# A change to a kernel

A Trainium2 kernel in Tile. Each change is traced through the code before it is run; then its result is given, and at the end why.

## The inputs

From the reference program:

~~~python
D_MODEL = 2048
BATCH = 1
SEQ = 256
DEPTH = 1
GRID_W = 64
NA_HEADS = 8
NA_HEAD_DIM = 128
NA_WIN_ROWS = 8
NA_WIN_COLS = 16
NA_WIDTH = NA_HEADS * NA_HEAD_DIM
MLA_HEADS = 8
MLA_Q_RANK = 512
MLA_KV_RANK = 512
MLA_NOPE_DIM = 128
MLA_ROPE_DIM = 64
MLA_V_DIM = 128
MLA_QK_DIM = MLA_NOPE_DIM + MLA_ROPE_DIM
MLA_WIDTH = MLA_HEADS * MLA_V_DIM
ROPE_THETA = 10000.0
Q_BLOCK = 128
D_FF = 5632
PL_DIM = 256
NORM_EPS = 1e-6
NEG_INF = -1e30
IN_SIZES = (NA_WIDTH, NA_WIDTH, NA_WIDTH, MLA_Q_RANK, MLA_KV_RANK, MLA_ROPE_DIM, D_MODEL, D_MODEL)
N_IN = NA_WIDTH * 3 + MLA_Q_RANK + MLA_KV_RANK + MLA_ROPE_DIM + 2 * D_MODEL
kernel_name = "hybrid_na2d_mla_macaron_encoder"
_first_inputs = setup_inputs
_narrow_inputs = setup_inputs
~~~

The reference program's inputs, by name, type and shape:

~~~text
x: float32 [1, 256, 2048]
p: float32 [1, 1, 256, 256]
ffn1_norm: float32 [1, 2048]
ffn1_w_gate: float32 [1, 2048, 5632]
ffn1_w_up: float32 [1, 2048, 5632]
ffn1_w_down: float32 [1, 5632, 2048]
mix_norm: float32 [1, 2048]
w_in: float32 [1, 2048, 8256]
q_a_norm: float32 [1, 512]
w_uq: float32 [1, 512, 1536]
kv_a_norm: float32 [1, 512]
w_ukv: float32 [1, 512, 2048]
na_rpb: float32 [1, 8, 15, 31]
w_branch_a: float32 [1, 1024, 2048]
w_branch_b: float32 [1, 1024, 2048]
w_out: float32 [1, 2048, 2048]
ffn2_norm: float32 [1, 2048]
ffn2_w_gate: float32 [1, 2048, 5632]
ffn2_w_up: float32 [1, 2048, 5632]
ffn2_w_down: float32 [1, 5632, 2048]
pl_norm: float32 [1, 2048]
w_pl: float32 [1, 256, 2048]
w_pl_gate: float32 [1, 2048, 2048]
final_norm: float32 [2048]
~~~

## The kernel

This version passes the check below.

~~~python
from contextlib import ExitStack
import concourse.bass as bass
import concourse.tile as tile
from concourse import mybir
from concourse._compat import with_exitstack
F32 = mybir.dt.float32
F32R = mybir.dt.float32r
I32 = mybir.dt.int32
AF = mybir.ActivationFunctionType
ALU = mybir.AluOpType
AX = mybir.AxisListType
P = 128
T = 256
D = 2048
FF = 5632
NC_FF = FF // 512
EPS = 1e-6
PARTS = ((0, 4), (4, 8), (8, 11))
SEVEN = {2, 4, 6}
MLA_SCALE = 192 ** -0.5
NA_SCALE = 128 ** -0.5
@with_exitstack
def encoder_kernel(ctx, tc, x, p, ffn1_norm, ffn1_w_gate, ffn1_w_up, ffn1_w_down, mix_norm, w_in,
                   q_a_norm, w_uq, kv_a_norm, w_ukv, na_rpb, w_branch_a, w_branch_b, w_out,
                   ffn2_norm, ffn2_w_gate, ffn2_w_up, ffn2_w_down, pl_norm, w_pl, w_pl_gate,
                   final_norm, rope_cos, rope_sin, out):
    nc = tc.nc
    ctx.enter_context(tc.manual_schedule())
    cst = ctx.enter_context(tc.tile_pool(name="cst", bufs=1))
    act = ctx.enter_context(tc.tile_pool(name="act", bufs=1))
    mem = ctx.enter_context(tc.tile_pool(name="mem", bufs=1))
    tmp = ctx.enter_context(tc.tile_pool(name="tmp", bufs=2))
    psum = ctx.enter_context(tc.tile_pool(name="psum", bufs=1, space=bass.MemoryType.PSUM))
    V, S, G, PE = nc.vector, nc.scalar, nc.gpsimd, nc.tensor
    count = [0]
    def nm(s):
        count[0] += 1
        return f"{s}_{count[0]}"
    XPLACE = [("X0", 0), ("X0", 1), ("X2", 0), ("X3", 0), ("X4", 0), ("X3", 1), ("X6", 0), ("X7", 0)]
    HPLACE = [("H0", 0), ("H0", 1), ("H1", 0), ("H4", 0), ("H2", 0), ("H4", 1), ("H3", 0), ("H5", 0)]
    SLOT = ["X6", "X7", "H0", "H1", "H2", "W4", "W5", "H3", "H4", "H5", "Z"]
    def piece(tag, shape, dt=F32):
        return mem.tile(shape, dt, tag=tag, name=nm(tag))
    def slot(i, shape, dt=F32):
        return piece(SLOT[i], shape, dt)
    seven_on = [False]
    turn = {"acc": 0, "side": 0, "raw": 0}
    def psum_tile(i):
        return psum.tile([P, 512], F32, tag=f"B{i}", name=nm(f"B{i}"))
    def bank():
        turn["side"] += 1
        if seven_on[0]:
            return psum_tile((1, 2, 0)[turn["side"] % 3])
        return psum_tile(4 + turn["side"] % 4)
    def acc_bank():
        turn["acc"] += 1
        return psum_tile((turn["acc"] - 1) % 4)
    def raw_piece(shape):
        turn["raw"] += 1
        return piece(f"R{turn['raw'] % 3}", shape)
    grans = []
    tasks = {}
    step = [0]
    free = [f"W{i}" for i in range(6)]
    def at(d, fn):
        tasks.setdefault(step[0] + d, []).append(fn)
    def split(hi, lo, r):
        S.copy(hi, r)
        V.tensor_tensor(out=lo, in0=r, in1=hi.bitcast(F32), op=ALU.subtract)
    def triple(o, x, hi, lo, start, stop):
        xh, xl = x
        PE.matmul(o, xl, hi, start=start, stop=False)
        PE.matmul(o, xh, hi, start=False, stop=False)
        PE.matmul(o, xh, lo, start=False, stop=stop)
    class Unit:
        def __init__(self, src, K, N, xop, evac, by_token=False, xtile=None):
            self.src, self.K, self.N, self.xop, self.evac, self.by_token = src, K, N, xop, evac, by_token
            self.xtile = xtile or (lambda kt, t: tuple(a[:, t * P:t * P + P] for a in xop(kt)))
            self.per = 1024 // N
            self.load = 2 * self.per if N == 512 else self.per
            self.raw = self.ps = None
            self.kept = []
            self.early = not grans
            if self.early:
                self.load = 2
            for k0 in range(0, K, self.per):
                grans.append(Granule(self, k0, min(self.per, K - k0)))
    class Granule:
        pool = 4
        def __init__(self, u, k0, nk):
            self.u, self.k0, self.nk = u, k0, nk
            self.apart = u.by_token and k0 // nk > 3
            self.need = 0 if self.apart else 1
            self.tags = []
        def conv(self):
            u, k0, nk = self.u, self.k0, self.nk
            if k0 % u.load == 0:
                n = min(u.load, u.K - k0)
                if u.early and k0 < 12:
                    if k0 % 4 == 0:
                        u.space = piece(f"H{k0 // 4}", [P, 4, u.N])
                    u.raw = u.space[:, k0 % 4:k0 % 4 + 2, :]
                else:
                    u.raw = raw_piece([P, n, u.N])
                nc.sync.dma_start(u.raw, u.src(k0, n))
            r = u.raw[:, k0 % u.load:k0 % u.load + nk, :]
            both = slot(k0 // nk, [P, 2, nk, u.N], F32R) if self.apart else \
                piece(self.tags[0], [P, 2, nk, u.N], F32R)
            self.hi, self.lo = both[:, 0], both[:, 1]
            split(self.hi, self.lo, r)
        def matmuls(self):
            u, k0, nk, hi, lo = self.u, self.k0, self.nk, self.hi, self.lo
            if k0 == 0:
                u.ps = [acc_bank() for _ in range(2 if u.N == 512 else 1)]
            ps = u.ps
            for k in range(nk):
                kt = k0 + k
                if u.N < 512:
                    xh, xl = u.xop(kt)
                    o = ps[0][0:u.N, 0:T]
                    PE.matmul(o, hi[:, k, :], xl, start=(kt == 0), stop=False)
                    PE.matmul(o, hi[:, k, :], xh, start=False, stop=False)
                    PE.matmul(o, lo[:, k, :], xh, start=False, stop=(kt == u.K - 1))
                    continue
                one = u.by_token and kt >= 4
                for t in range(1 if one else 2):
                    triple(ps[t], u.xtile(kt, t), hi[:, k, :], lo[:, k, :], kt == 0, kt == u.K - 1)
                if one:
                    u.kept.append((kt, hi[:, k, :], lo[:, k, :]))
            if k0 + nk == u.K:
                if not u.by_token:
                    u.evac(ps)
                    return
                u.evac(ps, 0)
                for kt, a, b in u.kept:
                    triple(ps[1], u.xtile(kt, 1), a, b, False, kt == u.K - 1)
                u.evac(ps, 1)
    def unit(*a, **k):
        Unit(*a, **k)
    class Block:
        def __init__(self, srcs, form, n, done):
            self.srcs, self.form, self.done = srcs, form, done
            self.q = {}
            self.begun = set()
            self.last = max(i for i in SEVEN if i < n)
            for i in range(n):
                if i in SEVEN:
                    grans.append(SevenA(self, i))
                    grans.append(SevenB(self, i))
                else:
                    grans.append(Plain(self, i, i == n - 1))
        def early(self):
            q = self.q
            self.u, self.v = tmps("t")
            self.w, self.c = tmps("pt")
            S.copy(self.u, q[1])
            V.tensor_tensor(out=self.w, in0=q[6], in1=self.u, op=ALU.add)
            V.tensor_tensor(out=self.v, in0=q[7], in1=self.w, op=ALU.add)
            V.tensor_tensor(out=self.c, in0=q[5], in1=self.v, op=ALU.subtract)
            V.tensor_tensor(out=self.w, in0=q[5], in1=self.w, op=ALU.subtract)
        def late(self):
            q = self.q
            def first():
                V.tensor_tensor(out=self.u, in0=q[2], in1=self.u, op=ALU.add)
                V.tensor_tensor(out=self.v, in0=q[4], in1=self.v, op=ALU.add)
            def rest():
                V.tensor_tensor(out=self.c, in0=q[8], in1=self.c, op=ALU.add)
                V.tensor_tensor(out=self.w, in0=q[3], in1=self.w, op=ALU.add)
                self.done(self.u, self.w, self.v, self.c)
            return first, rest
        def load(self, i, raw):
            for w in range(2):
                d = raw[:, 2 * w:2 * w + 2, :]
                nc.sync.dma_start(d if w == 0 else d[:, ::-1, :], self.srcs[w](2 * i, 2))
        def add(self, n, x, hi, lo, stop):
            if n not in self.q:
                self.q[n] = psum_tile({1: 0, 6: 1, 7: 2, 3: 3, 2: 4, 4: 5, 5: 6, 8: 7}[n])
            triple(self.q[n], x, hi, lo, n not in self.begun, stop)
            self.begun.add(n)
    class Pair:
        pool, need = 6, 2
        def __init__(self, blk, i, end=False):
            self.blk, self.i, self.end, self.tags = blk, i, end, []
        def hilo(self, n):
            self.hi = piece(self.tags[0], [P, n, 512], F32R)
            self.lo = piece(self.tags[1], [P, n, 512], F32R)
    raws = {}
    class Plain(Pair):
        def conv(self):
            raw = raw_piece([P, 4, 512])
            self.blk.load(self.i, raw)
            self.hilo(4)
            split(self.hi, self.lo, raw)
        def matmuls(self):
            b, hi, lo = self.blk, self.hi, self.lo
            seven_on[0] = True
            f = b.form(self.i)
            for n, ws, fs in ((2, (0, 1), (1, 2)), (4, (0, 1), (0, 3)), (8, (3, 2), (0, 3)), (3, (3, 2), (1, 2))):
                for k in range(2):
                    b.add(n, f(fs[k]), hi[:, ws[k], :], lo[:, ws[k], :], self.end and k == 1)
            if self.end:
                return b.late()
    class SevenA(Pair):
        def conv(self):
            raw = raw_piece([P, 4, 512])
            raws[id(self.blk), self.i] = raw
            self.blk.load(self.i, raw)
            self.hilo(3)
            split(self.hi, self.lo, raw[:, 0:3, :])
            V.tensor_tensor(out=raw[:, 0:4:3, :], in0=raw[:, 0:3:2, :],
                            in1=raw[:, 3:4, :].to_broadcast([P, 2, 512]), op=ALU.add)
            V.tensor_tensor(out=raw[:, 2, :], in0=raw[:, 0, :], in1=raw[:, 2, :], op=ALU.add)
            V.tensor_tensor(out=raw[:, 1, :], in0=raw[:, 2, :], in1=raw[:, 1, :], op=ALU.add)
        def matmuls(self):
            b, hi, lo = self.blk, self.hi, self.lo
            seven_on[0] = True
            f = b.form(self.i)
            for n, w, x in ((1, 0, 1), (2, 1, 2), (3, 2, 6)):
                b.add(n, f(x), hi[:, w, :], lo[:, w, :], n == 1 and self.i == b.last)
    class SevenB(Pair):
        def conv(self):
            raw = raws.pop((id(self.blk), self.i))
            self.hilo(4)
            split(self.hi[:, 0:4:3, :], self.lo[:, 0:4:3, :], raw[:, 0:4:3, :])
            split(self.hi[:, 1:3, :], self.lo[:, 1:3, :], raw[:, 1:3, :])
        def matmuls(self):
            b, hi, lo = self.blk, self.hi, self.lo
            f = b.form(self.i)
            for n, w, x in ((5, 0, 4), (7, 3, 7), (4, 1, 3), (6, 2, 5)):
                b.add(n, f(x), hi[:, w, :], lo[:, w, :], n in (5, 6, 7) and self.i == b.last)
            if self.i == b.last:
                at(1, b.early)
    def rows(w, c0, N=512):
        def src(k0, nk):
            return w[k0 * P:(k0 + nk) * P, c0:c0 + N].rearrange("(k p) n -> p k n", p=P)
        return src
    ident = cst.tile([P, P], F32, name="ident")
    G.memset(ident, 1.0)
    G.affine_select(out=ident, in_=ident, pattern=[[1, P]], compare_op=ALU.is_equal,
                    fill=0.0, base=0, channel_multiplier=-1)
    grow = cst.tile([72, P], F32, name="grow")
    warm = cst.tile([P, 1], F32, name="warm")
    S.activation(warm, ident[:, 0:1], AF.Sigmoid)
    h = act.tile([P, 2, D], F32, name="h")
    xr = x[0].rearrange("(t p) d -> p t d", p=P)
    nc.sync.dma_start(h[:, :, 0:256], xr[:, :, 0:256])
    off = 0
    gcol = {}
    for nme, g in (("ffn1", ffn1_norm), ("mix", mix_norm), ("ffn2", ffn2_norm), ("pl", pl_norm),
                   ("qa", q_a_norm), ("kva", kv_a_norm)):
        n = g.shape[-1] // P
        (S if off == 0 else G).dma_start(grow[off:off + n, :], g[0].rearrange("(k p) -> k p", p=P))
        gcol[nme] = off
        off += n
    cosT = cst.tile([P, 2, 32], F32, name="cosT")
    sinT = cst.tile([P, 2, 32], F32, name="sinT")
    G.dma_start(cosT, rope_cos.rearrange("(t p) d -> p t d", p=P))
    G.dma_start(sinT, rope_sin.rearrange("(t p) d -> p t d", p=P))
    gT = cst.tile([P, 72], F32, name="gT")
    def gains(a, b):
        gps = bank()
        PE.transpose(gps[:, 0:b], grow[0:b, :], ident[0:b, 0:b])
        V.tensor_copy(gT[:, a:b], gps[:, a:b])
    xT = {}
    def split_bank(ps, dst, j, gc):
        hi = dst[:, 0, 2 * j:2 * j + 2, :]
        lo = dst[:, 1, 2 * j:2 * j + 2, :]
        if gc is None:
            S.copy(hi, ps.rearrange("p (k t) -> p k t", k=2))
            V.tensor_tensor(out=lo, in0=ps.rearrange("p (k t) -> p k t", k=2), in1=hi.bitcast(F32), op=ALU.subtract)
            return
        for k in range(2):
            g = gT[:, gc + 2 * j + k:gc + 2 * j + k + 1]
            S.activation(hi[:, k, :], ps[:, k * T:k * T + T], AF.Copy, scale=g)
        for k in range(2):
            g = gT[:, gc + 2 * j + k:gc + 2 * j + k + 1]
            pk = ps[:, k * T:k * T + T]
            V.scalar_tensor_tensor(out=lo[:, k, :], in0=pk, scalar=g, in1=hi[:, k, :].bitcast(F32),
                                   op0=ALU.mult, op1=ALU.subtract)
    def transpose_chunk(srcs, dst, gc=None, js=(0, 1)):
        for j in js:
            ps = bank()
            for k in range(2):
                for t in range(2):
                    PE.transpose(ps[:, k * T + t * P:k * T + t * P + P],
                                 srcs[t][:, (2 * j + k) * P:(2 * j + k + 1) * P], ident)
            split_bank(ps, dst, j, gc)
    def new_xT(n, gname, js=(0, 1)):
        if 0 in js:
            xT[n] = piece(("X0", "X2", "X3", "X4")[n], [P, 2, 4, T], F32R)
        transpose_chunk([h[:, t, n * 512:n * 512 + 512] for t in range(2)], xT[n], gcol[gname] + 4 * n, js)
    forms = {}
    def sums(a, o):
        def both(out, x, y, op):
            V.tensor_tensor(out=out, in0=x, in1=y, op=op)
        both(o[:, 0, :], a[:, 0, :], a[:, 3, :], ALU.subtract)
        both(o[:, 3, :], a[:, 1, :], a[:, 0, :], ALU.subtract)
        both(o[:, 1, :], o[:, 0, :], a[:, 1, :], ALU.subtract)
        both(o[:, 2, :], a[:, 2, :], o[:, 1, :], ALU.add)
    def plain_tiles(src, i):
        ps = bank()
        for j, (k, t) in enumerate(((0, 1), (0, 0), (1, 0), (1, 1))):
            PE.transpose(ps[:, j * P:j * P + P], src(t, 2 * i + k), ident)
        return ps
    def h_tile(t, kt):
        return h[:, t, kt * P:kt * P + P]
    shared = {}
    def place(where, i):
        tag, half = where[i]
        if i in SEVEN:
            return piece(tag, [P, 2, 8, P], F32R)
        if half == 0:
            shared[tag] = piece(tag, [P, 2, 2, 4, P], F32R)
        return shared[tag][:, half]
    def scaled(o, ps, gc):
        if gc is None:
            S.copy(o, ps)
            return
        for k in range(2):
            S.activation(o[:, k * T:k * T + T], ps[:, k * T:k * T + T], AF.Copy, scale=gT[:, gc + k:gc + k + 1])
    def plain_form(f, ps, gc):
        hi, lo = [f[:, b, 0:4, :].rearrange("p a b -> p (a b)") for b in range(2)]
        scaled(hi, ps, gc)
        if gc is None:
            V.tensor_tensor(out=lo, in0=ps, in1=hi.bitcast(F32), op=ALU.subtract)
            return
        for k in range(2):
            c = slice(k * T, k * T + T)
            V.scalar_tensor_tensor(out=lo[:, c], in0=ps[:, c], scalar=gT[:, gc + k:gc + k + 1],
                                   in1=hi[:, c].bitcast(F32), op0=ALU.mult, op1=ALU.subtract)
    def make_form(where, i, j, src, gc=None):
        ps = plain_tiles(src, j)
        f = place(where, i)
        if i not in SEVEN:
            plain_form(f, ps, gc)
            return f
        z = piece("Z", [P, 8, P])
        scaled(z[:, 0:4, :].rearrange("p a b -> p (a b)"), ps, gc)
        sums(z[:, 0:4, :], z[:, 4:8, :])
        split(f[:, 0, 1:8], f[:, 1, 1:8], z[:, 1:8, :])
        return f
    def new_forms(n, gname):
        for i in (2 * n, 2 * n + 1):
            forms[i] = make_form(XPLACE, i, i, h_tile, gcol[gname] + 2 * i)
    zs = []
    def first_form(i):
        ps = plain_tiles(h_tile, i)
        f = forms[i] = place(XPLACE, i)
        if i not in SEVEN:
            plain_form(f, ps, 2 * i)
            return
        if not zs:
            zs.append(piece("Z", [P, 4, 4, P]))
        z = zs[0][:, i // 2]
        scaled(z.rearrange("p a b -> p (a b)"), ps, 2 * i)
        split(f[:, 0, 0:4], f[:, 1, 0:4], z)
    def more_form(i):
        e = tmp.tile([P, 4, P], F32, tag="pt", name=nm("e"))
        sums(zs[0][:, i // 2], e)
        at(1, lambda: split(forms[i][:, 0, 4:8], forms[i][:, 1, 4:8], e))
    def first_tile(kt, t):
        f = forms[kt // 2]
        n = ((1, 0), (2, 3))[kt % 2][t]
        return f[:, 0, n, :], f[:, 1, n, :]
    def form_of(table):
        def form(i):
            f = table[i]
            return lambda n: (f[:, 0, n, :], f[:, 1, n, :])
        return form
    def xop(kt):
        d = xT[kt // 4]
        return d[:, 0, kt % 4, :], d[:, 1, kt % 4, :]
    def square_sum(src, o):
        j = tmp.tile([P, 512], F32, tag="s", name=nm("sq"))
        S.activation(j, src, AF.Square, accum_out=o)
    def small(shape, dt=F32, tag=None):
        return cst.tile(shape, dt, tag=tag or nm("c"), name=nm("sm"))
    def rsqrt(z, n):
        k1 = small([P, n], I32, tag=f"rk1{n}")
        k2 = small([P, n], I32, tag=f"rk2{n}")
        zh = small([P, n], tag=f"rzh{n}")
        w = small([P, n], tag=f"rw{n}")
        V.tensor_scalar(out=k1, in0=z.bitcast(I32), scalar1=1, scalar2=None, op0=ALU.logical_shift_right)
        V.tensor_scalar(out=zh, in0=z, scalar1=-0.5, scalar2=None, op0=ALU.mult)
        V.tensor_scalar(out=k2, in0=k1, scalar1=-1.0, scalar2=float(0x5F3759DF), op0=ALU.mult, op1=ALU.add)
        y = k2.bitcast(F32)
        r = small([P, n])
        for k in range(3):
            yn = r if k == 2 else small([P, n], tag=f"ry{n}{k}")
            if n == 1:
                V.scalar_tensor_tensor(out=w, in0=zh, scalar=y, in1=y, op0=ALU.mult, op1=ALU.mult)
            else:
                V.tensor_tensor(out=w, in0=zh, in1=y, op=ALU.mult)
                V.tensor_tensor(out=w, in0=w, in1=y, op=ALU.mult)
            V.scalar_tensor_tensor(out=yn, in0=w, scalar=1.5, in1=y, op0=ALU.add, op1=ALU.mult)
            y = yn
        return r
    def rstd_of(ss, n):
        z = small([P, 2], tag="rz")
        V.tensor_scalar(out=z, in0=ss, scalar1=1.0 / n, scalar2=EPS, op0=ALU.mult, op1=ALU.add)
        return rsqrt(z, 2)
    stats = {}
    def stat_chunk(phase, n):
        if phase not in stats:
            stats[phase] = small([P, 2, 4])
        for t in range(2):
            square_sum(h[:, t, n * 512:n * 512 + 512], stats[phase][:, t, n:n + 1])
    rstd = {}
    def stat_done(phase):
        s2 = small([P, 2], tag="rs2")
        V.tensor_reduce(out=s2, in_=stats[phase], axis=AX.X, op=ALU.add)
        r = rstd[phase] = rstd_of(s2, D)
        if phase in ("ffn1", "ffn2"):
            half[phase] = small([P, 2])
            V.tensor_scalar(out=half[phase], in0=r, scalar1=0.5, scalar2=None, op0=ALU.mult)
    half = {}
    def next_stat(phase, n, d):
        def f():
            stat_chunk(phase, n)
            if n == 3:
                stat_done(phase)
        at(d, f)
    def next_norm(phase, n):
        at(1, lambda: new_forms(n, phase))
        next_stat(phase, n, 2)
    def tmps(tag):
        return [tmp.tile([P, 512], F32, tag=tag, name=nm(tag)) for _ in range(2)]
    def ffn(phase, wg, wu, wd, nxt):
        hidden = {}
        def hidden_forms(c, a, d):
            m = c % 4
            def tr(j):
                i = 2 * m + j
                hidden[i] = make_form(HPLACE, i, j, lambda t, kt: a[t][:, kt * P:kt * P + P])
            for j in range(2):
                at(d[j], lambda j=j: tr(j))
        def gated(c):
            def done(c11, c12, c21, c22):
                r, rh = rstd[phase], half[phase]
                s = tmps("s")
                for t, (g, u) in enumerate(((c11, c12), (c21, c22))):
                    S.activation(s[t], g, AF.Silu, scale=r[:, t:t + 1])
                    V.scalar_tensor_tensor(out=u, in0=u, scalar=rh[:, t:t + 1], in1=s[t],
                                           op0=ALU.mult, op1=ALU.mult)
                hidden_forms(c, [c12, c22], (1, 1))
            return done
        def added(n, final):
            def done(c11, c12, c21, c22):
                for k, t, o in ((n, 0, c11), (n, 1, c21), (n + 1, 0, c12), (n + 1, 1, c22)):
                    hs = h[:, t, k * 512:k * 512 + 512]
                    if final:
                        V.tensor_tensor(out=hs, in0=hs, in1=o, op=ALU.add)
                    else:
                        G.dma_start(hs, o, accum_op=ALU.add)
                if not final:
                    return
                if n == 0:
                    at(1, lambda: new_xT(0, nxt))
                    at(1, lambda: new_xT(1, nxt, (0,)))
                    at(2, lambda: new_xT(1, nxt, (1,)))
                    next_stat(nxt, 0, 2)
                    next_stat(nxt, 1, 3)
                else:
                    at(2, lambda: new_xT(2, nxt))
                    at(3, lambda: new_xT(3, nxt))
                    next_stat(nxt, 2, 4)
                    next_stat(nxt, 3, 5)
            return done
        hold = {}
        def gate_evac(ps):
            at(4, lambda: gate_late(ps))
        def gate_late(ps):
            r = rstd[phase]
            hold["a"] = tmps("t")
            for t in range(2):
                S.activation(hold["a"][t], ps[t], AF.Silu, scale=r[:, t:t + 1])
        def up_evac(ps):
            rh = half[phase]
            a = hold.pop("a")
            for t in range(2):
                V.scalar_tensor_tensor(out=a[t], in0=ps[t], scalar=rh[:, t:t + 1], in1=a[t],
                                       op0=ALU.mult, op1=ALU.mult)
            hidden_forms(0, a, (1, 2))
        for c0, c1 in PARTS:
            for c in range(c0, c1):
                if grans:
                    Block([rows(wg, c * 512), rows(wu, c * 512)], form_of(forms), 8, gated(c))
                else:
                    unit(rows(wg, 0), 16, 512, None, gate_evac, xtile=first_tile)
                    unit(rows(wu, 0), 16, 512, None, up_evac, xtile=first_tile)
            part = wd[c0 * 512:c1 * 512]
            for n in (0, 2):
                Block([rows(part, n * 512), rows(part, n * 512 + 512)], form_of(hidden), 2 * (c1 - c0),
                      added(n, c1 == NC_FF))
    def mixer():
        M = {}
        lat = {}
        def lat_evac(which, sl):
            def f(ps):
                r = rstd["mix"]
                z = tmps("t")
                ss = small([P, 2], tag="lss" + which)
                for t in range(2):
                    V.tensor_scalar(out=z[t], in0=ps[t], scalar1=r[:, t:t + 1], scalar2=None, op0=ALU.mult)
                def tr():
                    lat[which] = slot(sl, [P, 2, 4, T], F32R)
                    transpose_chunk(z, lat[which], gcol[which])
                    for t in range(2):
                        square_sum(z[t], ss[:, t:t + 1])
                    rstd[which] = rstd_of(ss, 512)
                at(1, tr)
            return f
        def lop(which):
            def f(kt):
                d = lat[which]
                return d[:, 0, kt, :], d[:, 1, kt, :]
            return f
        def rope(dst, src, t, heads, w1, w2):
            x1, x2 = src[:, :, 0:32], src[:, :, 32:64]
            c = cosT[:, t, :][:, None, :].to_broadcast([P, heads, 32])
            s = sinT[:, t, :][:, None, :].to_broadcast([P, heads, 32])
            V.tensor_tensor(out=dst[:, :, 0:32], in0=x1, in1=c, op=ALU.mult)
            V.tensor_tensor(out=w1, in0=x2, in1=s, op=ALU.mult)
            V.tensor_tensor(out=dst[:, :, 32:64], in0=x2, in1=c, op=ALU.mult)
            V.tensor_tensor(out=w2, in0=x1, in1=s, op=ALU.mult)
            V.tensor_tensor(out=dst[:, :, 0:32], in0=dst[:, :, 0:32], in1=w1, op=ALU.subtract)
            V.tensor_tensor(out=dst[:, :, 32:64], in0=dst[:, :, 32:64], in1=w2, op=ALU.add)
        def kr_evac(ps):
            krT = tmp.tile([64, T], F32, tag="s", name=nm("krT"))
            V.tensor_copy(krT, ps[0][0:64, 0:T])
            def tr1():
                r = rstd["mix"]
                b = bank()
                for t in range(2):
                    PE.transpose(b[:, t * 64:t * 64 + 64], krT[:, t * P:t * P + P], ident[0:64, 0:64])
                kr = []
                for t in range(2):
                    z = tmp.tile([P, 1, 64], F32, tag="s", name=nm("krz"))
                    V.tensor_scalar(out=z[:, 0, :], in0=b[:, t * 64:t * 64 + 64], scalar1=r[:, t:t + 1], scalar2=None,
                                    op0=ALU.mult)
                    o = tmp.tile([P, 2, 64], F32, tag="pt", name=nm("kro"))
                    w = small([P, 2, 32], tag="krw")
                    rope(o[:, 0:1, :], z, t, 1, w[:, 0:1, :], w[:, 1:2, :])
                    V.tensor_copy(o[:, 1, :], o[:, 0, :])
                    kr.append(o)
                def tr2():
                    M["qk_r"] = slot(6, [P, 6, T])
                    G.memset(M["qk_r"][64:128, 4, :], 0.0)
                    G.memset(M["qk_r"][0:64, 5, :], 0.0)
                    b2 = bank()
                    for t in range(2):
                        PE.transpose(b2[:, t * P:t * P + P], kr[t].rearrange("p a d -> p (a d)"), ident)
                    V.tensor_copy(M["qk_r"][0:64, 4, :], b2[0:64, 0:T])
                    V.tensor_copy(M["qk_r"][64:128, 5, :], b2[64:128, 0:T])
                at(2, tr2)
            at(1, tr1)
        def ukv_evac(u):
            def f(ps):
                if u == 0:
                    M["knv"] = [slot(2 + t, [P, 8, 256]) for t in range(2)]
                    M["knT"] = slot(4, [P, 8, T])
                for t in range(2):
                    o = M["knv"][t][:, 2 * u:2 * u + 2, :]
                    S.activation(o, ps[t].rearrange("p (a b) -> p a b", a=2), AF.Copy, scale=rstd["kva"][:, t:t + 1])
                def tr():
                    b = bank()
                    for j in range(2):
                        for t in range(2):
                            PE.transpose(b[:, j * T + t * P:j * T + t * P + P], M["knv"][t][:, 2 * u + j, 0:P], ident)
                    V.tensor_copy(M["knT"][:, 2 * u:2 * u + 2, :], b.rearrange("p (a b) -> p a b", a=2))
                at(1, tr)
            return f
        def uq_evac(u):
            def f(ps):
                if u == 0:
                    M["q"] = [slot(7 + t, [P, 1536]) for t in range(2)]
                    M["qnT"] = slot(5, [P, 8, T])
                for t in range(2):
                    S.activation(M["q"][t][:, u * 512:u * 512 + 512], ps[t], AF.Copy, scale=rstd["qa"][:, t:t + 1])
                if u == 2:
                    q3 = [q.rearrange("p (h d) -> p h d", d=192) for q in M["q"]]
                    def qn(j):
                        def g():
                            b = bank()
                            for k in range(2):
                                for t in range(2):
                                    PE.transpose(b[:, k * T + t * P:k * T + t * P + P], q3[t][:, 2 * j + k, 0:P], ident)
                            S.copy(M["qnT"][:, 2 * j:2 * j + 2, :], b.rearrange("p (a b) -> p a b", a=2))
                        return g
                    qr = []
                    def rp():
                        for t in range(2):
                            o = tmp.tile([P, 8, 64], F32, tag="s", name=nm("qro"))
                            w = tmp.tile([P, 2, 8, 32], F32, tag="pt", name=nm("qrw"))
                            rope(o, q3[t][:, :, P:192], t, 8, w[:, 0], w[:, 1])
                            qr.append(o)
                    def rt():
                        for j in range(2):
                            b = bank()
                            for k in range(2):
                                for t in range(2):
                                    v = qr[t].rearrange("p h d -> p (h d)")
                                    PE.transpose(b[:, k * T + t * P:k * T + t * P + P],
                                                 v[:, (2 * j + k) * P:(2 * j + k + 1) * P], ident)
                            V.tensor_copy(M["qk_r"][:, 2 * j:2 * j + 2, :], b.rearrange("p (a b) -> p a b", a=2))
                    at(1, rp)
                    for j in range(4):
                        at(1 + j, qn(j))
                    at(4, rt)
                    mla_attention(6)
            return f
        def softmax_pair(holder, key, kind):
            src = holder[key]
            v3 = src.rearrange("p (a b) -> p a b", a=2)
            mx = small([P, 2], tag="mx" + str(key))
            V.tensor_reduce(out=mx, in_=v3, axis=AX.X, op=ALU.max)
            nb = small([P, 2], tag="nb" + str(key))
            sc = MLA_SCALE if kind == "mla" else 1.0
            V.tensor_scalar(out=nb, in0=mx, scalar1=-sc, scalar2=None, op0=ALU.mult)
            def ex():
                sm = small([P, 2], tag="sm" + str(key))
                rc = small([P, 2], tag="rc" + str(key))
                pr = src if kind == "na" else tmp.tile([P, 512], F32, tag="s", name=nm("P"))
                for j in range(2):
                    S.activation(pr[:, j * T:j * T + T], src[:, j * T:j * T + T], AF.Exp, bias=nb[:, j:j + 1],
                                 scale=sc, accum_out=sm[:, j:j + 1])
                V.reciprocal(out=rc, in_=sm)
                for j in range(2):
                    V.tensor_scalar(out=pr[:, j * T:j * T + T], in0=pr[:, j * T:j * T + T], scalar1=rc[:, j:j + 1],
                                    scalar2=None, op0=ALU.mult)
                holder[key] = pr
            at(1, ex)
        def pv_steps(heads, holder, vsl, dst, reverse):
            pts = []
            def B():
                for j in range(2):
                    b = bank()
                    for kt in range(2):
                        for t in range(2):
                            PE.transpose(b[:, kt * T + t * P:kt * T + t * P + P],
                                         holder[t][:, j * T + kt * P:j * T + kt * P + P], ident)
                    pt = tmp.tile([P, 2, T], F32, tag="pt", name=nm("PT"))
                    if reverse:
                        V.tensor_copy(pt.rearrange("p k (a b) -> p (k a) b", b=64),
                                      b.rearrange("p (a b) -> p a b", b=64)[:, :, ::-1])
                    else:
                        S.copy(pt, b.rearrange("p (a b) -> p a b", a=2))
                    pts.append(pt)
            def C():
                b = bank()
                for j in range(2):
                    for kt in range(2):
                        PE.matmul(b[:, j * T:j * T + T], vsl(heads[j], kt), pts[j][:, kt, :],
                                  start=(kt == 0), stop=(kt == 1))
                b3 = b.rearrange("p (a b) -> p a b", a=2)
                sel = slice(heads[0], heads[1] + 1, heads[1] - heads[0])
                hi, lo = dst[0][:, sel, :], dst[1][:, sel, :]
                S.copy(hi, b3)
                V.tensor_tensor(out=lo, in0=b3, in1=hi.bitcast(F32), op=ALU.subtract)
            return B, C
        def mla_attention(d0):
            def start():
                M["ob"] = [slot(i, [P, 8, T], F32R) for i in range(2)]
            at(d0, start)
            def run(pair, d):
                holder = {}
                heads = [4 * (pair // 2) + pair % 2 + 2 * j for j in range(2)]
                def A(t):
                    def g():
                        b = bank()
                        c = slice(t * P, t * P + P)
                        for j in range(2):
                            hd = heads[j]
                            PE.matmul(b[:, j * T:j * T + T], M["qnT"][:, hd, c], M["knT"][:, hd, :], start=True, stop=False)
                            PE.matmul(b[:, j * T:j * T + T], M["qk_r"][:, hd // 2, c],
                                      M["qk_r"][:, 4 + hd % 2, :], start=False, stop=True)
                        holder[t] = b
                        softmax_pair(holder, t, "mla")
                    return g
                at(d, A(0))
                at(d + 1, A(1))
                def rest():
                    B, C = pv_steps(heads, holder, lambda hd, kt: M["knv"][kt][:, hd, P:256], M["ob"], False)
                    B()
                    at(1, C)
                at(d + 3, rest)
            for pair in range(4):
                run(pair, d0 + 5 * pair)
            def bias():
                M["bias"] = [slot(2 + t, [P, 8, 4, 64]) for t in range(2)]
                for r in range(4):
                    bt = M["bias"][r // 2][64 * (r % 2):64 * (r % 2) + 64]
                    for i in range(4):
                        G.dma_start(bt[:, :, i, :],
                                    bass.AP(tensor=na_rpb.tensor, offset=na_rpb.offset + (7 - r + i) * 31 + 15 - 63,
                                            ap=[[1, 64], [465, 8], [1, 64]]))
                for r in range(4):
                    q = M["bias"][r // 2][64 * (r % 2):64 * (r % 2) + 64].rearrange("p a i c -> p (a i) c")
                    G.affine_select(out=q[:, :, 0:48], in_=q[:, :, 0:48], pattern=[[0, 32], [1, 48]],
                                    compare_op=ALU.is_ge, fill=-1e30, base=-55, channel_multiplier=1)
                    G.affine_select(out=q[:, :, 16:64], in_=q[:, :, 16:64], pattern=[[0, 32], [-1, 48]],
                                    compare_op=ALU.is_ge, fill=-1e30, base=54, channel_multiplier=-1)
            at(d0 + 21, bias)
        def na_qk_evac(which, u, sl):
            def f(ps):
                r = rstd["mix"]
                if u == 0:
                    M[which] = slot(sl, [P, 8, T])
                z = tmps("t")
                for t in range(2):
                    V.tensor_scalar(out=z[t], in0=ps[t], scalar1=r[:, t:t + 1], scalar2=None, op0=ALU.mult)
                def tr():
                    for j in range(2):
                        b = bank()
                        for k in range(2):
                            for t in range(2):
                                PE.transpose(b[:, k * T + t * P:k * T + t * P + P],
                                             z[t][:, (2 * j + k) * P:(2 * j + k + 1) * P], ident)
                        o = M[which][:, 4 * u + 2 * j:4 * u + 2 * j + 2, :]
                        if which == "nq":
                            V.tensor_copy(o.rearrange("p h (a b) -> p (h a) b", b=64),
                                          b.rearrange("p (a b) -> p a b", b=64)[:, :, ::-1])
                        else:
                            S.copy(o, b.rearrange("p (a b) -> p a b", a=2))
                at(1, tr)
            return f
        def na_v_evac(u):
            def f(ps):
                if u == 0:
                    M["nv"] = slot(9, [P, 2, 1024])
                for t in range(2):
                    S.activation(M["nv"][:, t, u * 512:u * 512 + 512], ps[t], AF.Copy, scale=rstd["mix"][:, t:t + 1])
                if u == 1:
                    na_attention(10)
            return f
        def na_attention(d0):
            def start():
                M["oa"] = [slot(6, [P, 8, T], F32R), slot(10, [P, 8, T], F32R)]
            at(d0, start)
            def run(pair, d):
                holder = {}
                heads = [2 * pair, 2 * pair + 1]
                def A(t):
                    def g():
                        b = bank()
                        c = slice(t * P, t * P + P)
                        for j in range(2):
                            hd = 2 * pair + j
                            PE.matmul(b[:, j * T:j * T + T], M["nq"][:, hd, c], M["nk"][:, hd, :], start=True, stop=True)
                        s = tmp.tile([P, 512], F32, tag="s", name=nm("P"))
                        V.scalar_tensor_tensor(out=s, in0=b, scalar=NA_SCALE,
                                               in1=M["bias"][t][:, 2 * pair:2 * pair + 2].rearrange("p a i c -> p (a i c)"),
                                               op0=ALU.mult, op1=ALU.add)
                        holder[t] = s
                        softmax_pair(holder, t, "na")
                    return g
                at(d, A(0))
                at(d + 1, A(1))
                def rest():
                    B, C = pv_steps(heads, holder, lambda hd, kt: M["nv"][:, kt, hd * P:hd * P + P], M["oa"], True)
                    B()
                    at(1, C)
                at(d + 3, rest)
            for pair in range(4):
                run(pair, d0 + 5 * pair)
        def gb_evac(n):
            def f(ps):
                if n == 0:
                    M["sgb"] = [slot(4 + t, [P, D]) for t in range(2)]
                for t in range(2):
                    S.activation(M["sgb"][t][:, n * 512:n * 512 + 512], ps[t], AF.Sigmoid, scale=rstd["mix"][:, t:t + 1])
            return f
        hold = {}
        def ga_evac(n):
            def f(ps):
                hold["s"] = tmps("s")
                for t in range(2):
                    S.activation(hold["s"][t], ps[t], AF.Sigmoid, scale=rstd["mix"][:, t:t + 1])
            return f
        def ya_evac(n):
            def f(ps):
                hold["t"] = tmps("t")
                for t in range(2):
                    V.tensor_tensor(out=hold["t"][t], in0=ps[t], in1=hold["s"][t], op=ALU.mult)
            return f
        def yb_evac(n):
            def f(ps):
                a = hold["t"]
                w = tmps("s")
                for t in range(2):
                    V.tensor_tensor(out=w[t], in0=ps[t], in1=M["sgb"][t][:, n * 512:n * 512 + 512], op=ALU.mult)
                    V.tensor_tensor(out=a[t], in0=a[t], in1=w[t], op=ALU.add)
                def tr():
                    M[("m", n)] = slot([7, 8, 9, 2][n], [P, 2, 4, T], F32R)
                    transpose_chunk(a, M[("m", n)])
                at(1, tr)
            return f
        def oop(key):
            def f(kt):
                o = M[key]
                return o[0][:, kt, :], o[1][:, kt, :]
            return f
        def mop(kt):
            d = M[("m", kt // 4)]
            return d[:, 0, kt % 4, :], d[:, 1, kt % 4, :]
        def wout_evac(n):
            def f(ps):
                for t in range(2):
                    hs = h[:, t, n * 512:n * 512 + 512]
                    V.tensor_tensor(out=hs, in0=ps[t], in1=hs, op=ALU.add)
                next_norm("ffn2", n)
            return f
        wi = w_in[0]
        unit(rows(wi, 3584), 16, 512, xop, lat_evac("kva", 0))
        unit(rows(wi, 4096, 64), 16, 64, xop, kr_evac)
        unit(rows(wi, 3072), 16, 512, xop, lat_evac("qa", 1))
        for u in range(4):
            unit(rows(w_ukv[0], u * 512), 4, 512, lop("kva"), ukv_evac(u))
        for u in range(3):
            unit(rows(w_uq[0], u * 512), 4, 512, lop("qa"), uq_evac(u))
        for u in range(2):
            unit(rows(wi, u * 512), 16, 512, xop, na_qk_evac("nq", u, 7))
        for u in range(2):
            unit(rows(wi, 1024 + u * 512), 16, 512, xop, na_qk_evac("nk", u, 8))
        for u in range(2):
            unit(rows(wi, 2048 + u * 512), 16, 512, xop, na_v_evac(u))
        for n in range(4):
            unit(rows(wi, 6208 + n * 512), 16, 512, xop, gb_evac(n))
        for n in range(4):
            unit(rows(wi, 4160 + n * 512), 16, 512, xop, ga_evac(n))
            unit(rows(w_branch_a[0], n * 512), 8, 512, oop("oa"), ya_evac(n))
            unit(rows(w_branch_b[0], n * 512), 8, 512, oop("ob"), yb_evac(n))
        for n in range(4):
            unit(rows(w_out[0], n * 512), 16, 512, mop, wout_evac(n))
    def embedding():
        E = {}
        def start():
            E["p"] = slot(4, [P, 2, 256])
            G.dma_start(E["p"], p[0, 0].rearrange("(t p) d -> p t d", p=P))
            E["fg"] = slot(1, [P, D])
            G.dma_start(E["fg"], final_norm[None, :].to_broadcast([P, D]))
            E["hg"] = [slot(2 + t, [P, D]) for t in range(2)]
        def ptr():
            E["pT"] = slot(0, [P, 2, 2, T], F32R)
            b = bank()
            for k in range(2):
                for t in range(2):
                    PE.transpose(b[:, k * T + t * P:k * T + t * P + P], E["p"][:, t, k * P:k * P + P], ident)
            split_bank(b, E["pT"], 0, None)
        def gate_evac(n):
            def f(ps):
                E["s"] = tmps("s")
                for t in range(2):
                    S.activation(E["s"][t], ps[t], AF.Sigmoid, scale=rstd["pl"][:, t:t + 1])
            return f
        def gained(n, t):
            c = slice(n * 512, n * 512 + 512)
            V.tensor_tensor(out=E["hg"][t][:, c], in0=h[:, t, c], in1=E["fg"][:, c], op=ALU.mult)
        def pl_evac(n):
            def f(ps):
                a = tmps("t")
                c = slice(n * 512, n * 512 + 512)
                for t in range(2):
                    V.tensor_tensor(out=a[t], in0=ps[t], in1=E["s"][t], op=ALU.mult)
                def add():
                    for t in range(2):
                        hs = h[:, t, c]
                        V.tensor_tensor(out=hs, in0=hs, in1=a[t], op=ALU.add)
                def rest():
                    stat_chunk("fin", n)
                def gain():
                    for t in range(2):
                        gained(n, t)
                    if n == 2:
                        s3 = small([P, 2])
                        V.tensor_reduce(out=s3, in_=stats["fin"][:, :, 0:3], axis=AX.X, op=ALU.add)
                        E["s3"] = small([P, 2])
                        V.tensor_scalar(out=E["s3"], in0=s3, scalar1=D * EPS, scalar2=None, op0=ALU.add)
                at(1, add)
                at(2, rest)
                at(4, gain)
            return f
        def last_pl_evac(ps):
            last = slot(8, [P, 2, 512])
            E["t"] = [last[:, t, :] for t in range(2)]
            V.tensor_copy(E["t"][0], ps[0])
            S.copy(E["t"][1], ps[1])
        def last_gate_evac(ps, t):
            s = tmp.tile([P, 512], F32, tag="s", name=nm("s"))
            sq = tmp.tile([P, 512], F32, tag="pt", name=nm("sq"))
            a = E["t"][t]
            ss = small([P, 2])
            for i in range(2):
                c = slice(256 * i, 256 * i + 256)
                hs = h[:, t, 1536 + 256 * i:1536 + 256 * i + 256]
                if i == 0:
                    for b in range(2):
                        cb = slice(256 * b, 256 * b + 256)
                        S.activation(s[:, cb], ps[t][:, cb], AF.Sigmoid, scale=rstd["pl"][:, t:t + 1])
                V.tensor_tensor(out=a[:, c], in0=a[:, c], in1=s[:, c], op=ALU.mult)
                V.tensor_tensor(out=hs, in0=hs, in1=a[:, c], op=ALU.add)
                S.activation(sq[:, c], hs, AF.Square, accum_out=ss[:, i:i + 1])
            z = small([P, 1])
            V.tensor_tensor(out=z, in0=ss[:, 0:1], in1=ss[:, 1:2], op=ALU.add)
            V.tensor_scalar(out=z, in0=z, scalar1=E["s3"][:, t:t + 1], scalar2=1.0 / D, op0=ALU.add, op1=ALU.mult)
            r = rsqrt(z, 1)
            hg = E["hg"][t]
            o = out[0, t * P:t * P + P, :]
            for i in range(4):
                c = slice(512 * i, 512 * i + 512)
                if i == 3:
                    V.scalar_tensor_tensor(out=hg[:, c], in0=h[:, t, c], scalar=r, in1=E["fg"][:, c],
                                           op0=ALU.mult, op1=ALU.mult)
                elif i == 1:
                    S.activation(hg[:, c], hg[:, c], AF.Copy, scale=r)
                else:
                    V.tensor_scalar(out=hg[:, c], in0=hg[:, c], scalar1=r, scalar2=None, op0=ALU.mult)
                nc.sync.dma_start(o[:, c], hg[:, c])
        def pop(kt):
            return E["pT"][:, 0, kt, :], E["pT"][:, 1, kt, :]
        E["start"], E["ptr"] = start, ptr
        for n in range(4):
            if n < 3:
                unit(rows(w_pl_gate[0], n * 512), 16, 512, xop, gate_evac(n))
            if n == 2:
                unit(rows(w_pl[0], 1536), 2, 512, pop, last_pl_evac)
            if n < 3:
                unit(rows(w_pl[0], n * 512), 2, 512, pop, pl_evac(n))
        unit(rows(w_pl_gate[0], 1536), 16, 512, xop, last_gate_evac, by_token=True)
        return E
    ffn("ffn1", ffn1_w_gate[0], ffn1_w_up[0], ffn1_w_down[0], "mix")
    mixer()
    ffn("ffn2", ffn2_w_gate[0], ffn2_w_up[0], ffn2_w_down[0], "pl")
    first_pl = len(grans)
    E = embedding()
    tasks.setdefault(first_pl, []).append(E["start"])
    tasks.setdefault(first_pl + 4, []).append(E["ptr"])
    todo = [0]
    def convert():
        while todo[0] < len(grans):
            e = grans[todo[0]]
            if e.need:
                can = [w for w in free if int(w[1]) < e.pool]
                if len(can) < e.need:
                    return
                e.tags = can[:e.need]
                for w in e.tags:
                    free.remove(w)
            elif todo[0] > step[0] + 3:
                return
            e.conv()
            todo[0] += 1
            if step[0] < 0:
                return
    idle = bank()
    for _ in range(18):
        PE.transpose(idle[:, 0:P], ident, ident)
    gains(0, 16)
    step[0] = -1
    first_form(0)
    for _ in range(14):
        PE.transpose(idle[:, 0:P], ident, ident)
    for a, b in ((256, 512), (512, 1024), (1024, 1536)):
        convert()
        nc.sync.dma_start(h[:, :, a:b], xr[:, :, a:b])
        if a == 256:
            first_form(1)
    def late_stat(n):
        def f():
            stat_chunk("ffn1", n)
            if n == 3:
                stat_done("ffn1")
        return f
    for i in range(2, 8):
        tasks.setdefault(i - 2, []).append(lambda i=i: first_form(i))
    for n in range(4):
        tasks.setdefault(6 + n, []).append(late_stat(n))
    for i in SEVEN:
        tasks.setdefault(4 + i, []).append(lambda i=i: more_form(i))
    tasks.setdefault(14, []).append(lambda: gains(16, 72))
    for g, e in enumerate(grans):
        step[0] = g
        ends = isinstance(e, Plain) and e.end
        if g > 5 and not ends:
            convert()
        if g == 0:
            nc.sync.dma_start(h[:, :, 1536:2048], xr[:, :, 1536:2048])
        seven_on[0] = isinstance(e, Pair)
        more = e.matmuls()
        if ends:
            for fn in tasks.pop(g, []):
                fn()
            more[0]()
            convert()
            more[1]()
        for fn in tasks.pop(g, []):
            fn()
        if g <= 5:
            convert()
        free.extend(e.tags)
    assert not tasks, sorted(tasks)
_INS = ['x', 'p', 'ffn1_norm', 'ffn1_w_gate', 'ffn1_w_up', 'ffn1_w_down', 'mix_norm', 'w_in',
        'q_a_norm', 'w_uq', 'kv_a_norm', 'w_ukv', 'na_rpb', 'w_branch_a', 'w_branch_b', 'w_out',
        'ffn2_norm', 'ffn2_w_gate', 'ffn2_w_up', 'ffn2_w_down', 'pl_norm', 'w_pl', 'w_pl_gate',
        'final_norm']
_OUTS = [((1, 256, 2048), 'float32')]
def _rope_tables(np):
    pos = np.arange(256, dtype=np.float32)
    inv = (1.0 / (np.float32(10000.0) ** (np.arange(0, 64, 2, dtype=np.float32) / np.float32(64)))).astype(np.float32)
    ang = pos[:, None] * inv[None, :]
    return np.cos(ang).astype(np.float32), np.sin(ang).astype(np.float32)
def kernel(**inputs):
    import numpy as _np
    import concourse.bacc as _bacc
    import concourse.tile as _tile
    from concourse import mybir as _mybir
    from concourse.bass_utils import run_bass_kernel_spmd as _run
    nc = _bacc.Bacc("TRN2", target_bir_lowering=False, num_devices=1)
    arrays, args = {}, []
    data = [(name, _np.ascontiguousarray(inputs[name])) for name in _INS]
    cos, sin = _rope_tables(_np)
    data += [("rope_cos", cos), ("rope_sin", sin)]
    for name, a in data:
        arrays[f"in_{name}_dram"] = a
        args.append(nc.dram_tensor(f"in_{name}_dram", a.shape, _mybir.dt.from_np(a.dtype), kind="ExternalInput").ap())
    for i, (shape, dtype) in enumerate(_OUTS):
        dt = _mybir.dt.from_np(_np.dtype(dtype))
        args.append(nc.dram_tensor(f"out_{i}_dram", shape, dt, kind="ExternalOutput").ap())
    with _tile.TileContext(nc) as tc:
        encoder_kernel(tc, *args)
    r = _run(nc, [arrays], core_ids=[0])
    return r.results[0]["out_0_dram"]
~~~

## The check

Each version is built for the chip and then run in the instruction-level simulator with its race detector on. The run must end, and the outputs must be finite and agree with the reference within bounds. A version can fail by a data race, a semaphore race, a deadlock, NaN or inf, wrong values, a read of memory that it has not written, or a refusal by the build. The simulator fills memory that was never written with NaN and refuses most reads of bytes that still belong to an earlier tile. Tile gives a tile its slot at its first write; tiles of one tag take their slots in the order in which the code first writes them, while other ready work may be reordered; a deadlock over slots is found when the kernel is built. The race detector takes semaphore waits and drains, with what follows from them, as order. Queue order serves between TensorE's matmuls and transposes, except in the row-tile case below; on another engine it does not order a compute instruction's write after an earlier compute instruction's read, whatever the distance. It also counts as data races, when nothing orders them, two engines on one PSUM bank and 32-partition quadrant, reads included; two matmuls from different row tiles of one tiling mode into one bank and quadrant; and two Pool instructions in which different Q7 cores both read or both write the same 16 partitions, the cores being counted from each operand's start partition. A wait on an engine's compute instruction covers its earlier compute instructions. Most reads of SBUF or PSUM bytes last written under another tensor's name are refused, padding included.

## Change 1, to the kernel above

~~~diff
--- before.py
+++ after.py
@@ -163,9 +163,9 @@
             def first():
                 V.tensor_tensor(out=self.u, in0=q[2], in1=self.u, op=ALU.add)
                 V.tensor_tensor(out=self.v, in0=q[4], in1=self.v, op=ALU.add)
-            def rest():
                 V.tensor_tensor(out=self.c, in0=q[8], in1=self.c, op=ALU.add)
                 V.tensor_tensor(out=self.w, in0=q[3], in1=self.w, op=ALU.add)
+            def rest():
                 self.done(self.u, self.w, self.v, self.c)
             return first, rest
         def load(self, i, raw):
@@ -199,6 +199,7 @@
                 for k in range(2):
                     b.add(n, f(fs[k]), hi[:, ws[k], :], lo[:, ws[k], :], self.end and k == 1)
             if self.end:
+                turn["acc"] = 0
                 return b.late()
     class SevenA(Pair):
         def conv(self):
@@ -337,10 +338,10 @@
         z = piece("Z", [P, 8, P])
         scaled(z[:, 0:4, :].rearrange("p a b -> p (a b)"), ps, gc)
         sums(z[:, 0:4, :], z[:, 4:8, :])
-        split(f[:, 0, 1:8], f[:, 1, 1:8], z[:, 1:8, :])
+        at(1, lambda: split(f[:, 0, 1:8], f[:, 1, 1:8], z[:, 1:8, :]))
         return f
     def new_forms(n, gname):
-        for i in (2 * n, 2 * n + 1):
+        for i in (2 * n + 1, 2 * n):
             forms[i] = make_form(XPLACE, i, i, h_tile, gcol[gname] + 2 * i)
     zs = []
     def first_form(i):
@@ -432,7 +433,7 @@
             def tr(j):
                 i = 2 * m + j
                 hidden[i] = make_form(HPLACE, i, j, lambda t, kt: a[t][:, kt * P:kt * P + P])
-            for j in range(2):
+            for j in (1, 0):
                 at(d[j], lambda j=j: tr(j))
         def gated(c):
             def done(c11, c12, c21, c22):
@@ -458,8 +459,8 @@
                     at(1, lambda: new_xT(0, nxt))
                     at(1, lambda: new_xT(1, nxt, (0,)))
                     at(2, lambda: new_xT(1, nxt, (1,)))
-                    next_stat(nxt, 0, 2)
-                    next_stat(nxt, 1, 3)
+                    next_stat(nxt, 0, 5)
+                    next_stat(nxt, 1, 6)
                 else:
                     at(2, lambda: new_xT(2, nxt))
                     at(3, lambda: new_xT(3, nxt))
~~~

### Trace

1. The hunks, in order.
 - `Block.late`: the adds on `q[8]` (bank 7) and `q[3]` (bank 3) move from `rest` to `first`.
 - `Plain.matmuls`: `turn["acc"] = 0` at a block's end, which touches B0 to B3 numbering.
 - `make_form`: the `split` of `z` (tag Z) into `f` is put off one step.
 - `new_forms`: index order becomes 2n+1, 2n (X tags).
 - `hidden_forms`: the loop becomes `(1, 0)` (H tags).
 - `added`: statistics of chunks 0 and 1 move from steps 2, 3 to 5, 6.

2. `late`. At an end granule the loop runs `e.matmuls()`, then the popped tasks, then `more[0]()`, `convert()`, `more[1]()`. `early` was queued by `at(1, b.early)` at the last SevenB, one granule before the end Plain, so `self.c` and `self.w` are written by the popped tasks. `q[8]` and `q[3]` got their last matmul in this granule. Each add has one PSUM input. Closed by the pop standing before `more[0]()`.

3. `turn["acc"]`. Through ffn1 two units took four banks, so the count is 4 and the reset to 0 gives the same residue. The mixer takes 71 banks (2+1+2+8+6+12+8+24+8), residue 3; after ffn2 the embedding starts at B0, B1 instead of B3, B0. Does any accumulation straddle the reset? Blocks use `psum_tile` directly, and the units' evacuations are earlier in code. Only names change; closed.

4. Deferred `split`. Is Z rewritten before the split reads it? One SEVEN index occurs per hidden chunk or per `new_forms` call, and chunks are 11 granules apart, wout units 8. Is `f` read too early? Chunk 3 ends at g, `tr` runs at g+1, the split at g+2; the down block reads form 6 from g+8. In the last part form 4 is read from g+6. The lambda binds local `f` and `z`. Closed on timing.

5. `added` statistics. n=0 ends at g; the n=2 block of the last part has 8 granules (plain 0, 1, 2A, 2B, 3, 4A, 4B, 5). Tasks at g+5, g+6 read h columns 0 to 1023, while that block's own `added` writes columns 1024 up at g+8. `stat_done` follows at g+13; the first unit that needs `rstd["mix"]` ends at g+16. Closed.

6. `hidden_forms` order. `place` says `if half == 0: shared[tag] = piece(...)`, then `return shared[tag][:, half]`. HPLACE gives index 0 = ("H0", 0) and index 1 = ("H0", 1), so index 0 must come first. In ffn1 chunk 0 passes `(1, 2)`: j=1 is listed first but due at step 2, so index 0 still precedes. Chunk 4 has m=0 and comes from `gated` with `(1, 1)`: both fall on the same step, and the list now holds j=1, then j=0.

7. Chunk 4 followed through. `tr(1)` calls `place(HPLACE, 1)`; `shared["H0"]` is still the tile of chunk 0. `hidden[1]` becomes half 1 of that old tile and `plain_form` writes it. `tr(0)` then makes a new H0 tile, stored in `hidden[0]`. Pool `mem` has `bufs=1`, so the new tile's first write needs the old tile released, and release follows all its accessors. Those now include the matmuls of Plain 1 in part 2's down block, which read `hidden[1]`. These stand after Plain 0's matmuls on TensorE, which read `hidden[0]`, the new tile. So the new tile waits for Plain 1, Plain 1 follows Plain 0, and Plain 0 waits for the new tile: a cycle.

8. Can reordering open it? `tc.manual_schedule()` is entered, and Plain 0 and Plain 1 accumulate into the same banks, for instance `q[2]` with `start` on Plain 0, so their order is also a data dependency. The cycle stays.

9. `new_forms` order. XPLACE 0 and 1 share X0. At n=0 index 1 comes first and takes the `shared["X0"]` of `first_form` in ffn1. Between them `new_xT` makes `xT[0]` under tag X0, and its first write needs the ffn1 tile released. That tile now has accessors in ffn2, which depend on the mixer, which reads `xT[0]`: a second cycle. The X3 pair is safe: index 3 (half 0) comes at n=1, index 5 at n=2. H4 likewise: 3 before 5.

10. Ranking: step 7's slot cycle comes first in the program and holds on any schedule; step 9 repeats it. Both are waits for a slot, so the build should find the deadlock before any value is computed or any stale read occurs. The other hunks close. Forecast: a deadlock over the H0 slot.

Verdict before the run: it deadlocks (chance of passing: 3 in 100).

### Result

The version deadlocked.

~~~text
DeadlockException: Deadlock detected!
Tile H0_367_2445 (needed by I-2446, InstTensorCopy from kernel.py::318) is waiting for a slot of tag 'H0' of pool 'mem' (bufs=1); all of that tag's slots are held by H0_89_604.
Tile R0_382_2550 (needed by I-2551, InstDMACopy from kernel.py::174) is waiting for a slot of tag 'R0' of pool 'mem' (bufs=1); all of that tag's slots are held by R0_358_2395.
If the tiles on a line above must be live at the same time, raise bufs= for their tag or give some of them another tag.
  line 1030, in kernel: with _tile.TileContext(nc) as tc:
~~~

## Trying a fix

Step 7 found it: H0_367_2445 is chunk 4's new tile, H0_89_604 chunk 0's, and the R0 load likely queues behind. Step 9 names the X0 twin. `place` must allocate at whichever half comes first; mending it there cures both and keeps both new orders.

~~~diff
--- before.py
+++ after.py
@@ -311,6 +311,7 @@
         if i in SEVEN:
             return piece(tag, [P, 2, 8, P], F32R)
-        if half == 0:
-            shared[tag] = piece(tag, [P, 2, 2, 4, P], F32R)
+        if tag in shared:
+            return shared.pop(tag)[:, half]
+        shared[tag] = piece(tag, [P, 2, 2, 4, P], F32R)
         return shared[tag][:, half]
     def scaled(o, ps, gc):
~~~

The first half met makes the tile and the second takes it out of `shared`, so no form lands in an older tile. The pairs 0, 1 and 3, 5 are complete in every part, the three-chunk one included, and in both X passes, so the parity cannot slip. No space is added. The deferred `split` still precedes its readers by several granules. A second, hidden fault remains possible but looks unlikely. Chance of passing: 92 in 100.

The patched version deadlocked.

~~~text
DeadlockException: Deadlock detected!
Tile X7_897_5853 (needed by I-5859, InstActivation from kernel.py::275) is waiting for a slot of tag 'X7' of pool 'mem' (bufs=1); all of that tag's slots are held by X7_32_316.
Tile R1_932_6026 (needed by I-6027, InstDMACopy from kernel.py::105) is waiting for a slot of tag 'R1' of pool 'mem' (bufs=1); all of that tag's slots are held by R1_911_5897.
If the tiles on a line above must be live at the same time, raise bufs= for their tag or give some of them another tag.
  line 1031, in kernel: with _tile.TileContext(nc) as tc:
~~~

### A second try, on top of the first

The first cause stands: the H0 and X0 waits are gone. The patch fell short, since `place` treated every tag it keeps as a pair. In XPLACE index 7 is ("X7", 0) and no ("X7", 1) follows, so `first_form(7)` left X7_32 in `shared`, and `new_forms(3)` took it out for ffn2. Its release then waits for accessors in ffn2, while the mixer needs X7_897, likely the "qa" `lat` tile from `slot(1)`, and ffn2 depends on the mixer: a cycle. The R1 load is likely held up behind it. HPLACE has the same slip at ("H5", 0), where chunk 3 leaves a tile for chunk 7. A tile may stay in `shared` only where `where` also lists its tag with half 1.

~~~diff
--- before.py
+++ after.py
@@ -313,6 +313,8 @@
         if tag in shared:
             return shared.pop(tag)[:, half]
-        shared[tag] = piece(tag, [P, 2, 2, 4, P], F32R)
-        return shared[tag][:, half]
+        f = piece(tag, [P, 2, 2, 4, P], F32R)
+        if (tag, 1) in where:
+            shared[tag] = f
+        return f[:, half]
     def scaled(o, ps, gc):
         if gc is None:
~~~

X7 and H5 get a fresh tile at each call, as in the passing kernel, and X0, X3, H0 and H4 still pair in either order. Indices 0, 1, 3 and 5 occur in all three parts, so no paired tile is left over. No space is added. What remains is the put-off `split` and the moved statistics, which the recount finds ahead of their readers; a fault hidden there is the remaining risk. Chance of passing: 93 in 100.

The patched version passed the check.

The second message and the pass bear out the lone tag X7 as the second fault; the patch cures it and keeps both new orders, giving up nothing of the change. Not run on a chip. No run tested the other hunks alone. "so no form lands in an older tile" was false: index 7 did, under X7 and H5.

## Why change 1 failed

The deciding rule is Tile's: with `bufs=1`, a slot is free only after all accessors of the tile that holds it. A form placed in an older tile therefore adds its own readers to that release.

The old order protected these lines: half 0 came before half 1 on every later round, in `range(2)` as in `(2 * n, 2 * n + 1)`, so the half that creates the tile always ran first.

The second fault follows the same rule from the other side. A tile kept for a partner that does not exist goes to a form of a later round, and any other tile of that tag that the code writes in between then waits for that form's readers. The old `if half == 0` made a fresh tile at each call for a lone tag as well; that had kept index 7 of both tables out of an older tile. Only under X7 does this close a cycle, since the mixer writes tiles of that tag between the two forms; between chunks 3 and 7 no other H5 tile is written, so that reuse alone closes none.

On a chip. The build stops while the instructions are being ordered, so no program exists and nothing reaches a chip.

The trace in hindsight. Steps 6 and 7 decided it: index 1 taking half 1 of the old H0 tile, then the wait circle; the first message confirms the H0 pair.

Step 4 is false twice. "the down block reads form 6 from g+8": the granules 0, 1, 2A, 2B, 3, 4A, 4B, 5, 6A start at g+1, so the first read is at g+9. "One SEVEN index occurs per hidden chunk or per `new_forms` call": with m=0 or n=0 there is none, so at most one. The closing holds with both corrected.

Step 9's X0 cycle was named by no message and not run by itself; the patched version does not have it, since `place` creates the tile at whichever half comes first. Step 8's use of `tc.manual_schedule()` rests on an unseen definition, but its accumulation argument suffices.

To carry over. When a change reorders calls that share a cached tile, check that the call which creates the tile still precedes those that only look it up, also on later rounds, where a stale entry hides the error and keeps a single slot held. A cure that makes the order free must also leave no entry for a later round to take where another tile of that tag is written in between and the later round depends on it.
